# A change to a kernel

A Trainium2 kernel in Tile for eight cores. Each change is traced through the code before it is run; then its result is given, and at the end why.

## The inputs

From the reference program:

~~~python
D_MODEL = 1024
BATCH = 1
SEQ = 1024
DEPTH = 1
CHUNK = 64
D_MIX = D_MODEL
SB_HEADS = 8
SB_HEAD_DIM = 64
D_SB = SB_HEADS * SB_HEAD_DIM
CONV_GROUPS = 8
D_CONV = D_MIX - D_SB
CONV_WIDTH = 3
Q_BLOCK = 128
D_IN_PROJ = 3 * D_SB + 3 * D_CONV
PEER_HEADS = 8
N_KEYS = 128
N_EXPERTS = N_KEYS * N_KEYS
D_KEY = 256
D_HALF = D_KEY // 2
TOPK_HALF = 16
TOPK = 16
TOKEN_BLOCK = 128
EPS = 1e-6
kernel_name = "hymba_stickbreak_shortconv_peer_block"
_drawn_inputs = setup_float32
def setup_float32(seed: int = 0) -> dict:
    key = jax.random.key(0)
    ks = jax.random.split(key, 16)
    f32 = jnp.float32
    def gain(k, n):
        return (1.0 + 0.02 * jax.random.normal(k, (DEPTH, n))).astype(f32)
    return {
        "x": jax.random.normal(ks[0], (BATCH, SEQ, D_MODEL), f32),
        "norm1_g": gain(ks[1], D_MODEL),
        "w_in": jax.random.normal(ks[2], (DEPTH, D_MODEL, D_IN_PROJ), f32) * D_MODEL ** -0.5,
        "q_norm_g": gain(ks[3], SB_HEAD_DIM),
        "k_norm_g": gain(ks[4], SB_HEAD_DIM),
        "conv_w": jax.random.normal(ks[5], (DEPTH, CONV_WIDTH, D_CONV), f32) * CONV_WIDTH ** -0.5,
        "sb_out_g": gain(ks[6], D_SB),
        "conv_out_g": gain(ks[7], D_CONV),
        "w_out": jax.random.normal(ks[8], (DEPTH, D_MIX, D_MODEL), f32) * D_MIX ** -0.5,
        "norm2_g": gain(ks[9], D_MODEL),
        "peer_w_q": jax.random.normal(ks[10], (DEPTH, D_MODEL, PEER_HEADS * D_KEY), f32) * D_MODEL ** -0.5,
        "peer_sub_keys": jax.random.normal(ks[11], (DEPTH, 2, N_KEYS, D_HALF), f32) * D_HALF ** -0.5,
        "peer_u": jax.random.normal(ks[12], (DEPTH, N_EXPERTS, D_MODEL), f32) * D_MODEL ** -0.5,
        "peer_v": jax.random.normal(ks[13], (DEPTH, N_EXPERTS, D_MODEL), f32) * 0.5,
    }
def setup_float32(seed=0):
    import zlib
    import numpy as np
    out = dict(_drawn_inputs(seed))
    spreads = {}
    factors = {'q_norm_g': 11.161,
     'k_norm_g': 15.521,
     'conv_out_g': 2.81,
     'sb_out_g': 5.178,
     'norm2_g': 3.55}
    for name, (base, spread) in spreads.items():
        noise = np.random.default_rng([zlib.crc32(name.encode()), seed]).standard_normal(out[name].shape)
        drawn = base * np.exp(spread * noise) if base else spread * noise
        out[name] = __import__('jax').numpy.asarray(drawn.astype(out[name].dtype))
    for name, factor in factors.items():
        out[name] = (out[name] * factor).astype(out[name].dtype)
    return out
def setup_inputs():
    return {k: jnp.asarray(v).astype(jnp.bfloat16) for k, v in setup_float32(0).items()}
~~~

## The kernel

This version passes the check below.

~~~python
from concourse import mybir, bass
AF = mybir.ActivationFunctionType
OP = mybir.AluOpType
AX = mybir.AxisListType
BF = mybir.dt.bfloat16
F16 = mybir.dt.float16
F32 = mybir.dt.float32
I32 = mybir.dt.int32
GROUPS = [list(range(8))]
EPS = 1e-6
KB = 1024
NH = 2
TH = 512
TO = 64
BIG = 1.0e30
def input_shard_spec():
    cores = ("core_a", "core_b", "hbm")
    return {"peer_u": (None, cores, None), "peer_v": (None, cores, None)}
def kernel(tc, ins, outs):
    nc = tc.nc
    pid = nc.sync.partition_id()
    pida = nc.scalar.partition_id()
    x = ins["x"][0]
    out = outs[0][0]
    E = mybir.EngineType
    big_cm = tc.sbuf_pool(name="big", bufs=1)
    nrm_cm = tc.sbuf_pool(name="nrm", bufs=1)
    ps_cm = tc.psum_pool(name="ps", bufs=8)
    with big_cm as big, nrm_cm as nrm, ps_cm as psp:
        def bt(shape, dt, off, name):
            return big.tile(shape, dt, name=name, offset=off)
        turn = {}
        def rt(shape, dt, offs, name):
            turn[name] = turn.get(name, -1) + 1
            return bt(shape, dt, offs[turn[name] % len(offs)], name)
        def ps(shape=(128, 512), dt=F32, name="b", tag="b"):
            return psp.tile(list(shape), dt, name=name, tag=tag, bufs=3 if tag == "u" else 5)
        def bcast(dst, src, **kw):
            with tc.collective(replica_groups=GROUPS, shared_outs=[dst], sems=1) as cc:
                (r,) = cc.sems
                inc = cc.remote_dma_broadcast_einops(dst, src, remote_sem=r, **kw)
                cc.wait_inc(r, inc, acquire=[dst])
        g1t = nrm.tile([8, 128], BF, name="g1t")
        nc.scalar.dma_start(out=g1t[:], in_=ins["norm1_g"][0].rearrange("(a p) -> a p", p=128))
        xT = bt([128, 8, 1024], BF, 112 * KB, "xT")
        wraw = bt([128, 8, 6, 64], BF, 144 * KB, "wraw")
        wi = ins["w_in"][0].rearrange("(a p) (g c) -> p a g c", p=128, g=6)
        for d in range(8):
            nc.scalar.dma_start(out=wraw[:, d], in_=wi[:, d, :, bass.ds(pida * 64, 64)])
            nc.sync.dma_start_transpose(out=xT[:, d, :], in_=x[:, d * 128:(d + 1) * 128])
        gt = nrm.tile([28, 128], BF, name="gt")
        nc.vector.memset(gt[:], 0.0)
        nc.sync.dma_start(out=gt[16:17, 0:64], in_=ins["q_norm_g"][:, :])
        nc.sync.dma_start(out=gt[17:18, 0:64], in_=ins["k_norm_g"][:, :])
        nc.sync.dma_start(out=gt[17:20, 64:128], in_=ins["conv_w"][0][:, bass.ds(pid * 64, 64)])
        kT = nrm.tile([128, 2, 128], BF, name="keysT")
        for j in range(2):
            nc.sync.dma_start_transpose(out=kT[:, j, :], in_=ins["peer_sub_keys"][0, j])
        UT = [bt([128, 8, 1024], BF, 16 * KB * e, f"UT{e}") for e in range(2)]
        def load_u(e, d):
            nc.sync.dma_start_transpose(out=UT[e][:, d, :],
                                        in_=ins["peer_u"][0][e * 1024:(e + 1) * 1024, d * 128:(d + 1) * 128])
        wout = bt([128, 8, 1024], BF, 32 * KB, "wout")
        for r in range(8):
            load_u(0, r)
            if r == 0:
                nc.sync.dma_start(out=gt[0:8, :], in_=ins["norm2_g"][0].rearrange("(a p) -> a p", p=128))
                nc.sync.dma_start(out=gt[8:16, 0:64], in_=ins["sb_out_g"][0].rearrange("(a p) -> a p", p=64))
                nc.sync.dma_start(out=gt[8:16, 64:128], in_=ins["conv_out_g"][0].rearrange("(a p) -> a p", p=64))
            if r % 2 == 1:
                for half in range(2):
                    nc.sync.dma_start(out=wout[half * 64:half * 64 + 64, r - 1:r + 1],
                                      in_=ins["w_out"][0][half * 512 + (r - 1) * 64:half * 512 + (r + 1) * 64, :].rearrange("(r p) d -> p r d", p=64))
        xoT = []
        for h in range(NH):
            t = bt([128, 8, TO], BF, (144 + h) * KB, f"xoT{h}")
            nc.sync.dma_start(out=t[:], in_=xT[:, :, bass.ds(pid * TO + h * TH, TO)])
            xoT.append(t)
        wq = nrm.tile([128, 8, 256], BF, name="wq")
        ones = nrm.tile([128, 128], BF, name="ones")
        nc.vector.memset(ones[:], 1.0)
        blk = nrm.tile([128, 128], BF, name="blk")
        nc.vector.memset(blk[:], 0.0)
        nc.vector.memset(blk[0:64, 0:64], 1.0)
        nc.vector.memset(blk[64:128, 64:128], 1.0)
        idb = nrm.tile([128, 128], BF, name="idb")
        nc.gpsimd.affine_select(out=idb[:], in_=ones[:], pattern=[[1, 128]], base=0,
                                channel_multiplier=-1, compare_op=OP.is_equal, fill=0.0)
        tri = nrm.tile([128, 128], BF, name="tri")
        nc.gpsimd.affine_select(out=tri[:], in_=ones[:], pattern=[[-1, 128]], base=0,
                                channel_multiplier=1, compare_op=OP.is_gt, fill=0.0)
        hid = nrm.tile([128, 128], BF, name="hid")
        nc.gpsimd.tensor_tensor(hid[:], tri[:], idb[:], op=OP.add)
        nc.gpsimd.tensor_scalar(hid[:], hid[:], -BIG, None, op0=OP.mult)
        idf = nrm.tile([128, 128], F32, name="idf")
        nc.gpsimd.tensor_copy(idf[:], idb[:])
        iot = nrm.tile([128, 128], I32, name="iot")
        nc.gpsimd.iota(iot[:], pattern=[[1, 128]], base=0, channel_multiplier=0)
        iotc = nrm.tile([128, 50], I32, name="iotc")
        segs = []
        off = 0
        for a in range(8):
            nb = 16 // (a + 1)
            segs.append((a, off, nb))
            nc.gpsimd.iota(iotc[:, off:off + nb], pattern=[[1, nb]], base=a * 16, channel_multiplier=0)
            off += nb
        nc.gpsimd.iota(iotc[:, off:off + 8], pattern=[[16, 8]], base=8 * 16, channel_multiplier=0)
        tail_off = off
        iotm = nrm.tile([128, 128, 16], BF, name="iotm")
        nc.gpsimd.tensor_copy(iotm[:], iot[:].unsqueeze(2).to_broadcast([128, 128, 16]))
        sel = nrm.tile([128, 4, 128], BF, name="sel")
        nc.gpsimd.memset(sel[:], 0.0)
        def fill_sel():
            nc.vector.tensor_reduce(out=sel[:, 0, 0:16], in_=idb[:].rearrange("p (r i) -> p i r", i=16), axis=AX.X, op=OP.max)
            for m in range(1, 4):
                nc.vector.tensor_copy(sel[:, m, 32 * m:32 * m + 16], sel[:, 0, 0:16])
        epsc = nrm.tile([128, 1], F32, name="epsc")
        nc.vector.memset(epsc[:], EPS)
        pre = nrm.tile([128, 1], F32, name="pre")
        nc.scalar.activation(pre[:], epsc[:], AF.Sqrt)
        warm = ps(name="warm", tag="u")
        for _ in range(9):
            nc.tensor.matmul(warm[:], ones[:], ones[:, 0:1].to_broadcast([128, 512]), start=True, stop=True)
        g1p = ps([128, 8], BF, "g1p", "u")
        nc.tensor.transpose(g1p[:], g1t[:], idb[0:8, 0:8])
        g1c = nrm.tile([128, 8], F32, name="g1c")
        nc.vector.tensor_copy(g1c[:], g1p[:])
        N2 = [slice(0, 512), slice(512, 1024)]
        pj = [[ps(name=f"pj{g}{n}", tag="b" if n == 0 else "u") for n in range(2)] for g in range(3)]
        pcs = ps([128, 2, 4, 4], F32, name="pc")
        pc = [pcs[:, 0], pcs[:, 1]]
        wg = [bt([128, 384], F16, (96 + d) * KB, f"wg{d}") for d in range(8)]
        sq = [bt([128, 1024], BF, (160 + 2 * d) * KB, f"sq{d}") for d in range(8)]
        for d in range(8):
            with tc.high_priority():
                nc.vector.tensor_scalar(wg[d][:], wraw[:, d].rearrange("p g c -> p (g c)"), g1c[:, d:d + 1], None, op0=OP.mult)
            nc.vector.tensor_tensor(sq[d][:], xT[:, d, :], xT[:, d, :], op=OP.mult)
            if d % 2 == 1:
                nc.vector.tensor_tensor(sq[d][:], sq[d][:], sq[d - 1][:], op=OP.add)
        for n in range(2):
            for d in range(8):
                for g in range(3):
                    nc.tensor.matmul(pj[g][n][:], wg[d][:, g * 128:(g + 1) * 128], xT[:, d, N2[n]],
                                     start=(d == 0), stop=(d == 7))
            for j in range(4):
                for d in range(1, 8, 2):
                    c = n * 512 + j * 128
                    nc.tensor.matmul(pc[n][:, j, 0:1], sq[d][:, c:c + 128], ones[:, 0:1], start=(d == 1), stop=(d == 7))
        gp = ps([128, 28], BF, "gp")
        nc.tensor.transpose(gp[:], gt[:], idb[0:28, 0:28])
        gc = nrm.tile([128, 28], F32, name="gc")
        nc.vector.tensor_copy(gc[:], gp[:])
        gqk = nrm.tile([128, 1], F32, name="gqk")
        nc.vector.scalar_tensor_tensor(gqk[0:64], gc[0:64, 16:17], 8.0, gc[0:64, 17:18], op0=OP.mult, op1=OP.mult)
        H = slice(64, 128)
        L = slice(0, 64)
        f = []
        for n in range(2):
            o4 = 48 * KB + 8 * KB * n
            f.append(dict(
                sqk=bt([128, 512], BF, (182 + n) * KB, f"sqk{n}"),
                rr=nrm.tile([128, 3, 4], F32, name=f"rr{n}"),
                rk=nrm.tile([128, 4], F32, name=f"rk{n}"),
                wide=bt([128, 4, 2, 64], F32, o4, f"wide{n}"),
                qf=bt([64, 512], F32, o4 + 2 * KB, f"qf{n}"),
                iv=bt([64, 512], F32, o4 + 4 * KB, f"iv{n}"),
                iv2=bt([64, 512], F32, o4 + 6 * KB, f"ivq{n}"),
                q=bt([64, 512], F16, (176 + n) * KB, f"qT{n}"),
                k=bt([64, 512], F16, (178 + n) * KB, f"kN{n}"),
                vx=bt([128, 512], BF, (180 + n) * KB, f"vx{n}"),
                bc=bt([128, 512], BF, (150 + n) * KB, f"bc{n}"),
                v=bt([128, 4, 64], BF, 116 * KB + 512 * n, f"vs{n}"),
                u0=bt([128, 512], F32, 160 * KB + 8 * KB * n, f"u0{n}"),
                u=bt([128, 514], F32, 162 * KB + 8 * KB * n, f"uu{n}"),
                y=bt([128, 512], F32, 164 * KB + 8 * KB * n + 512, f"y{n}"),
                mixed=bt([128, TH], BF, (114 + n) * KB, f"mixed{n}")))
        mixed = [f[n]["mixed"] for n in range(2)]
        def squares(n):
            t = f[n]
            nc.scalar.activation(t["sqk"][:], pj[0][n][:], AF.Square)
            for j in range(4):
                nc.tensor.matmul(pc[n][:, j, 1:3], t["sqk"][:, j * 128:(j + 1) * 128], blk[:, 0:128:64], start=True, stop=True)
            nc.scalar.copy(t["vx"][:], pj[1][n][:])
            nc.vector.tensor_copy(t["k"][:], pj[0][n][H])
        def norms(n):
            t = f[n]
            rr = t["rr"]
            nc.vector.tensor_scalar(rr[:, 0], pc[n][:, :, 0], 1.0 / 1024, EPS, op0=OP.mult, op1=OP.add)
            for i in (1, 2):
                nc.vector.scalar_tensor_tensor(rr[:, i], rr[:, 0], 64 * EPS, pc[n][:, :, i], op0=OP.mult, op1=OP.add)
            if n == 0:
                nc.scalar.activation(rr[:], rr[:], AF.Sqrt)
                nc.vector.reciprocal(rr[:], rr[:])
            else:
                m = nrm.tile([128, 3, 4], F32, name="nt")
                a = nrm.tile([128, 3, 4], F32, name="na")
                nc.vector.tensor_copy(m[:], rr[:])
                nc.vector.tensor_scalar(a[:].bitcast(I32), m[:].bitcast(I32), 1, None, op0=OP.logical_shift_right)
                nc.vector.tensor_scalar(rr[:].bitcast(I32), a[:].bitcast(I32), -1.0, float(0x5F375A86), op0=OP.mult, op1=OP.add)
                for _ in range(3):
                    nc.vector.tensor_tensor(a[:], rr[:], rr[:], op=OP.mult)
                    nc.vector.scalar_tensor_tensor(a[:], a[:], -0.5, m[:], op0=OP.mult, op1=OP.mult)
                    nc.vector.scalar_tensor_tensor(rr[:], a[:], 1.5, rr[:], op0=OP.add, op1=OP.mult)
            wide = t["wide"]
            nc.vector.tensor_copy(wide[:], rr[:, 0:2].rearrange("p i j -> p j i").unsqueeze(3).to_broadcast([128, 4, 2, 64]))
            nc.vector.tensor_scalar(t["rk"][:], rr[:, 2], -1.0, None, op0=OP.mult)
            row = ps(name="row")
            for j in range(4):
                nc.tensor.matmul(row[:, j * 128:(j + 1) * 128], wide[:, j].rearrange("p i c -> p (i c)"), idf[:], start=True, stop=True)
            nc.scalar.activation(t["qf"][:], pj[0][n][L], AF.Identity, scale=gqk[L])
            nc.vector.tensor_tensor(t["q"][:], t["qf"][:], row[H], op=OP.mult)
            nc.scalar.copy(t["bc"][:], pj[2][n][:])
            vp = ps([128, 4, 64], BF, "vp")
            for j in range(4):
                nc.tensor.transpose(vp[:, j, :], t["vx"][L, j * 128:(j + 1) * 128], idb[0:64, 0:64])
            nc.scalar.copy(t["iv"][:], row[L])
            nc.scalar.activation(t["iv2"][:], row[L], AF.Square)
            nc.vector.tensor_tensor(t["v"][:], vp[:], rr[:, 0].unsqueeze(2).to_broadcast([128, 4, 64]), op=OP.mult)
        def conv_a(n):
            t = f[n]
            u = t["u"]
            nc.vector.tensor_tensor(t["u0"][H], t["vx"][H], t["bc"][H], op=OP.mult)
            nc.vector.tensor_tensor(u[H, 2:514], t["u0"][H], t["iv2"][:], op=OP.mult)
            if n == 0:
                nc.gpsimd.memset(u[H, 0:2], 0.0)
            else:
                nc.gpsimd.tensor_copy(u[H, 0:2], f[0]["u"][H, 512:514])
            nc.scalar.activation(t["y"][H], u[H, 2:514], AF.Identity, scale=gc[H, 19:20])
            nc.vector.tensor_tensor(t["u0"][H], t["bc"][L], t["iv"][:], op=OP.mult)
        def conv_b(n):
            t = f[n]
            u, y = t["u"], t["y"]
            nc.vector.scalar_tensor_tensor(y[H], u[H, 1:513], gc[H, 18:19], y[H], op0=OP.mult, op1=OP.add)
            nc.vector.scalar_tensor_tensor(y[H], u[H, 0:512], gc[H, 17:18], y[H], op0=OP.mult, op1=OP.add)
            nc.vector.tensor_tensor(t["mixed"][H, :], y[H], t["u0"][H], op=OP.mult)
        l2 = [bt([128, 512], F32, (96 + 2 * j) * KB, f"l2{j}") for j in range(8)]
        def attention(q, between=None):
            nj = 4 * q + 4
            S = None
            cols = {}
            for g in range(nj - 4, -1, -4):
                zs = {}
                for j in range(g + 3, g - 1, -1):
                    c0 = max(0, 128 * j - 512 * q)
                    N = 512 - c0
                    cols[j] = (c0, N)
                    diag = j >= 4 * q
                    z = ps(name="z")
                    nc.tensor.matmul(z[:, :N], f[j // 4]["k"][:, (j % 4) * 128:(j % 4) * 128 + 128], f[q]["q"][:, c0:512],
                                     start=True, stop=not diag)
                    if diag:
                        nc.tensor.matmul(z[:, 0:128], idb[:], hid[:], start=False, stop=True)
                    zs[j] = z
                for j in range(g + 3, g - 1, -1):
                    c0, N = cols[j]
                    z = zs[j]
                    sp = rt([128, 512], F16, [128 * KB, 129 * KB, 118 * KB, 119 * KB], "sp")
                    nc.scalar.activation(sp[:, c0:512], z[:, :N], AF.Softplus, scale=f[j // 4]["rr"][:, 2, j % 4:j % 4 + 1])
                    nc.scalar.activation(l2[j][:, :N], z[:, :N], AF.Softplus, scale=f[j // 4]["rk"][:, j % 4:j % 4 + 1])
                    C = ps(name="C")
                    nc.tensor.matmul(C[:, :N], tri[:], sp[:, c0:512], start=True, stop=(S is None))
                    if S is not None:
                        nc.tensor.matmul(C[:, c0p - c0:N], ones[:], S[:, c0p:512], start=False, stop=True)
                    if j > 0:
                        S2 = rt([128, 512], BF, [131 * KB, 132 * KB, 133 * KB], "S")
                        if S is None:
                            nc.vector.tensor_copy(S2[:, c0:512], sp[:, c0:512])
                        else:
                            if c0p > c0:
                                nc.vector.tensor_copy(S2[:, c0:c0p], sp[:, c0:c0p])
                            nc.vector.tensor_tensor(S2[:, c0p:512], sp[:, c0p:512], S[:, c0p:512], op=OP.add)
                        S = S2
                        c0p = c0
                    nc.vector.tensor_tensor(l2[j][:, :N], l2[j][:, :N], C[:, :N], op=OP.add)
                    if between and j == 2:
                        between()
            o = ps(name="o")
            for j in range(nj):
                c0, N = cols[j]
                a = rt([128, 512], BF, [134 * KB, 135 * KB, 130 * KB], "a")
                nc.scalar.activation(a[:, c0:512], l2[j][:, :N], AF.Exp, scale=-1.0)
                nc.tensor.matmul(o[0:64, c0:512], f[j // 4]["v"][:, j % 4, :], a[:, c0:512], start=(j == 0), stop=(j == nj - 1))
            return o
        def attend(q, o):
            nc.vector.tensor_copy(mixed[q][0:64, :], o[0:64, :])
        gob = nrm.tile([128, 8, TO], BF, name="gob")
        nc.gpsimd.tensor_copy(gob[:], gc[:, 8:16].unsqueeze(2).to_broadcast([128, 8, TO]))
        h2T = [bt([128, 8, 8, TO], BF, (64 + 8 * h) * KB, f"h2T{h}") for h in range(NH)]
        x1n = [bt([128, 1024], F32, (176 + 4 * h) * KB, f"x1n{h}") for h in range(NH)]
        x1q = bt([128, 8, 4, 32], F32, 184 * KB, "x1p")
        nc.gpsimd.memset(x1q[:], 0.0)
        x1p = [x1q, x1q]
        def post(h, while_out=None):
            t = "u" if h == 0 else "b"
            mr = bt([128, 8, TO], BF, 137 * KB, "mr")
            bcast(mr[:], mixed[h][:].rearrange("p (s t) -> p s t", s=8), rearrange="R p S t -> S p R t")
            msq = bt([128, 8, TO], BF, 138 * KB, "msq")
            nc.vector.tensor_tensor(msq[:], mr[:], mr[:], op=OP.mult)
            mp = ps(name="mp", tag=t)
            for r in range(8):
                nc.tensor.matmul(mp[:, :TO], blk[:], msq[:, r, :], start=(r == 0), stop=(r == 7))
            mg = bt([128, 8, TO], F16, 139 * KB, "mg")
            nc.vector.tensor_tensor(mg[:], mr[:], gob[:], op=OP.mult)
            im = nrm.tile([128, TO], F32, name="im")
            nc.scalar.activation(im[:], mp[:, :TO], AF.Sqrt, scale=1.0 / 512, bias=epsc[:])
            nc.vector.reciprocal(im[:], im[:])
            mn = bt([128, 8, TO], F16, 136 * KB, "mn")
            nc.vector.tensor_tensor(mn[:], mg[:], im[:].unsqueeze(1).to_broadcast([128, 8, TO]), op=OP.mult)
            xp = ps([128, 8, TO], F32, name="xp", tag=t)
            for d in range(8):
                for r in range(8):
                    nc.tensor.matmul(xp[:, d, :], wout[:, r, d * 128:(d + 1) * 128], mn[:, r, :], start=(r == 0), stop=(r == 7))
            if while_out:
                while_out()
            x1 = bt([128, 8, TO], F32, 140 * KB, "x1")
            nc.vector.tensor_tensor(x1[:], xp[:], xoT[h][:], op=OP.add)
            xs = bt([128, 8, TO], BF, 142 * KB, "xs")
            nc.vector.tensor_tensor(xs[:], x1[:], x1[:], op=OP.mult)
            np_ = ps(name="np", tag=t)
            for d in range(8):
                nc.tensor.matmul(np_[:, :TO], ones[:], xs[:, d, :], start=(d == 0), stop=(d == 7))
            xg = bt([128, 8, TO], F32, 112 * KB, "xg")
            nc.vector.tensor_tensor(xg[:], x1[:], gc[:, 0:8].unsqueeze(2).to_broadcast([128, 8, TO]), op=OP.mult)
            iv2 = nrm.tile([128, TO], F32, name="iv2")
            nc.scalar.activation(iv2[:], np_[:, :TO], AF.Sqrt, scale=1.0 / 1024, bias=epsc[:])
            nc.vector.reciprocal(iv2[:], iv2[:])
            ho = bt([128, 8, TO], BF, 143 * KB, "ho")
            nc.vector.tensor_tensor(ho[:], xg[:], iv2[:].unsqueeze(1).to_broadcast([128, 8, TO]), op=OP.mult)
            nc.gpsimd.tensor_copy(x1p[h][:, :, :, 0:16], x1[:].rearrange("p d (m i) -> p d m i", m=4))
            bcast(h2T[h][:], ho[:], repeat="R p a t -> S p R a t")
        def x1_natural(h):
            for n in range(2):
                xt = ps([128, 4, 128], F32, name="xt")
                for d in range(4):
                    nc.tensor.transpose(xt[:, d, :], x1p[h][:, n * 4 + d].rearrange("p m i -> p (m i)"), idf[:])
                nc.scalar.copy(x1n[h][:, N2[n]], xt[:].rearrange("p a b -> p (a b)"))
        prs = [None] * NH
        def router(h):
            qT = bt([128, 2, 512], F16, 144 * KB, "qT")
            enc = bt([128, 4, 2, 128], I32, 146 * KB, "enc")
            cand = bt([128, 4, 50], F32, 150 * KB, "cand")
            ra = bt([128, 4, 16, 16], BF, 151 * KB, "ra")
            rb = bt([128, 4, 16, 16], F32, 153 * KB, "rb")
            tmp = bt([128, 2, 128], F32, 157 * KB, "tmp")
            for m in range(2):
                qp = ps(name="qp")
                for d in range(8):
                    nc.tensor.matmul(qp[:], wq[:, d, m * 128:(m + 1) * 128], h2T[h][:, :, d, :], start=(d == 0), stop=(d == 7))
                nc.scalar.copy(qT[:, m, :], qp[:])
            vv = nrm.tile([128, 4, 2, 16], F32, name="vv")
            for t in range(4):
                spx = ps([128, 2, 128], F32, "spx")
                for j in range(2):
                    nc.tensor.matmul(spx[:, j, :], qT[:, j, t * 128:(t + 1) * 128], kT[:, j, :], start=True, stop=True)
                nc.vector.scalar_tensor_tensor(enc[:, t], spx[:].bitcast(I32), -128,
                                               iot[:].unsqueeze(1).to_broadcast([128, 2, 128]),
                                               op0=OP.bitwise_and, op1=OP.bitwise_or)
                for j in range(2):
                    ev = enc[:, t, j, :].bitcast(F32)
                    nc.vector.max(vv[:, t, j, 0:8], ev)
                    nc.vector.match_replace(tmp[:, j, :], vv[:, t, j, 0:8], ev, -3.0e38)
                    nc.vector.max(vv[:, t, j, 8:16], tmp[:, j, :])
            ii = nrm.tile([128, 4, 2, 16], I32, name="ii")
            nc.vector.tensor_scalar(ii[:], vv[:].bitcast(I32), 127, None, op0=OP.bitwise_and)
            ib = nrm.tile([128, 4, 2, 16], BF, name="ib")
            nc.vector.tensor_copy(ib[:], ii[:])
            for a, o, nb in segs:
                nc.vector.tensor_tensor(cand[:, :, o:o + nb], vv[:, :, 0, a:a + 1].to_broadcast([128, 4, nb]),
                                        vv[:, :, 1, 0:nb], op=OP.add)
            nc.vector.tensor_tensor(cand[:, :, tail_off:tail_off + 8], vv[:, :, 0, 8:16],
                                    vv[:, :, 1, 0:1].to_broadcast([128, 4, 8]), op=OP.add)
            ci = cand[:].bitcast(I32)
            nc.vector.scalar_tensor_tensor(ci, ci, -256, iotc[:].unsqueeze(1).to_broadcast([128, 4, 50]),
                                           op0=OP.bitwise_and, op1=OP.bitwise_or)
            top = nrm.tile([128, 4, 16], F32, name="top")
            for t in range(4):
                nc.vector.max(top[:, t, 0:8], cand[:, t, :])
                nc.vector.match_replace(tmp[:, 0, 0:50], top[:, t, 0:8], cand[:, t, :], -3.0e38)
                nc.vector.max(top[:, t, 8:16], tmp[:, 0, 0:50])
            pk = nrm.tile([128, 3, 4, 16], F32, name="pk")
            pos = nrm.tile([128, 4, 16], I32, name="pos")
            posb = nrm.tile([128, 4, 16], BF, name="posb")
            for j in range(2):
                if j == 0:
                    nc.vector.tensor_scalar(pos[:], top[:].bitcast(I32), 240, 4, op0=OP.bitwise_and, op1=OP.logical_shift_right)
                else:
                    nc.vector.tensor_scalar(pos[:], top[:].bitcast(I32), 15, None, op0=OP.bitwise_and)
                nc.vector.tensor_copy(posb[:], pos[:])
                for t in range(4):
                    nc.vector.tensor_tensor(ra[:, t], posb[:, t].unsqueeze(1).to_broadcast([128, 16, 16]),
                                            iotm[:, 0:16, :], op=OP.is_equal)
                    nc.vector.tensor_tensor(rb[:, t], ra[:, t], ib[:, t, j, :].unsqueeze(2).to_broadcast([128, 16, 16]), op=OP.mult)
                    nc.vector.tensor_reduce(out=pk[:, j, t, :], in_=rb[:, t].rearrange("p a k -> p k a"), axis=AX.X, op=OP.add)
            ex = nrm.tile([128, 4, 16], F32, name="ex")
            sm = nrm.tile([128, 4], F32, name="sm")
            nc.vector.tensor_tensor(ex[:], top[:], top[:, :, 0:1].to_broadcast([128, 4, 16]), op=OP.subtract)
            nc.scalar.activation(ex[:], ex[:], AF.Exp)
            nc.vector.tensor_reduce(out=sm[:], in_=ex[:], axis=AX.X, op=OP.add)
            nc.vector.reciprocal(sm[:], sm[:])
            nc.vector.tensor_tensor(pk[:, 2], ex[:], sm[:].unsqueeze(2).to_broadcast([128, 4, 16]), op=OP.mult)
            pkb = nrm.tile([128, 3, 4, 16], BF, name="pkb")
            nc.vector.tensor_copy(pkb[:], pk[:])
            pr = bt([16, 8, 3, TO], BF, 146 * KB, "prsend")
            for j in range(3):
                pp = ps([16, 512], BF, "pp")
                for t in range(4):
                    nc.tensor.transpose(pp[:, t * 128:(t + 1) * 128], pkb[:, j, t, :], idb[:])
                nc.scalar.copy(pr[:, :, j, :], pp[:].rearrange("k (s t) -> k s t", s=8))
            pb = nrm.tile([128, 3, TO], BF, name="pb", bufs=2)
            bcast(pb[:], pr[:], rearrange="R k S j t -> S (R k) j t")
            return pb
        Gr = [bt([128, 8, 16, TO], BF, (128 + 16 * h) * KB, f"Gr{h}") for h in range(NH)]
        def gates(h, pb):
            Gs = bt([128, 8, 16, TO], BF, 112 * KB, "Gs")
            gv = Gs[:].rearrange("p c i t -> p t (c i)")
            for c in range(TO // 16):
                ts = slice(c * 16, c * 16 + 16)
                A = bt([128, 128, 16], BF, (160 + 8 * (c % 2)) * KB, "ohA")
                B = bt([128, 128, 16], BF, (164 + 8 * (c % 2)) * KB, "ohB")
                nc.vector.tensor_tensor(A[:], iotm[:], pb[:, 0, ts].unsqueeze(1).to_broadcast([128, 128, 16]), op=OP.is_equal)
                nc.vector.tensor_tensor(B[:], iotm[:], pb[:, 1, ts].unsqueeze(1).to_broadcast([128, 128, 16]), op=OP.is_equal)
                nc.vector.tensor_tensor(B[:], B[:], pb[:, 2, ts].unsqueeze(1).to_broadcast([128, 128, 16]), op=OP.mult)
                for t4 in range(4):
                    g = ps([128, 4, 128], F32, "g")
                    for i in range(4):
                        t = t4 * 4 + i
                        nc.tensor.matmul(g[:, i, :], B[:, :, t], A[:, :, t], start=True, stop=True)
                    nc.scalar.copy(gv[:, c * 16 + t4 * 4:c * 16 + t4 * 4 + 4, :], g[:])
            bcast(Gr[h][:], Gs[:], rearrange="R p S i t -> S p R i t")
        W = [[bt([128, TH], BF, (80 + 16 * h + i) * KB, f"W{h}_{i}") for i in range(16)] for h in range(NH)]
        def up(h):
            for i in range(16):
                u = ps(name="u", tag="u")
                for d in range(8):
                    nc.tensor.matmul(u[:], UT[i // 8][:, d, (i % 8) * 128:(i % 8 + 1) * 128],
                                     h2T[h][:, :, d, :].rearrange("p r (m t) -> p m r t", t=16), start=(d == 0), stop=(d == 7))
                nc.scalar.activation(W[h][i][:], u[:], AF.Gelu)
        def weigh(h):
            for i in range(16):
                wv = W[h][i][:].rearrange("p (m r t) -> p m r t", m=4, r=8)
                nc.vector.tensor_tensor(wv, wv, Gr[h][:, :, i, :].rearrange("p r (m t) -> p m r t", t=16), op=OP.mult)
        def part_tile(h, m):
            return bt([128, 1024], BF, (64 + 2 * m) * KB, f"part{h}{m}")
        def down(h, m, V, part):
            for n in range(2):
                yp = ps(name=f"yp{n}", tag="u")
                for i in range(16):
                    nc.tensor.matmul(yp[:], W[h][i][:, m * 128:(m + 1) * 128], V[i // 4][:, i % 4, N2[n]],
                                     start=(i == 0), stop=(i == 15))
                if n == 0:
                    nc.scalar.copy(part[:, N2[n]], yp[:])
                else:
                    nc.vector.tensor_copy(part[:, N2[n]], yp[:])
        def total(h, m, rcv, fin):
            q = slice(32 * m, 32 * m + 16)
            for n in range(2):
                fp = ps(name="fp")
                nc.tensor.matmul(fp[:], sel[:, m, :], rcv[:, N2[n]], start=True, stop=True)
                nc.vector.tensor_tensor(fin[q, N2[n]], fp[q, :], x1n[h][q, N2[n]], op=OP.add)
        def store(h, m, fall):
            q = slice(32 * m, 32 * m + 16)
            nc.sync.dma_start(out=out[h * TH:(h + 1) * TH, :].rearrange("(r k p) d -> p k r d", p=16, k=4)[:, m], in_=fall[q])
        def second():
            norms(1)
            conv_a(1)
            conv_b(1)
        with tc.manual_schedule(engines={E.Activation, E.DVE}):
            squares(0)
            norms(0)
            o0 = attention(0, lambda: conv_a(0))
            conv_b(0)
            attend(0, o0)
            squares(1)
            post(0, second)
        nc.sync.dma_start(out=wq[:], in_=ins["peer_w_q"][0].rearrange("(a p) c -> p a c", p=128)[:, :, bass.ds(pid * 256, 256)])
        for d in range(8):
            load_u(1, d)
        o1 = attention(1)
        attend(1, o1)
        x1_natural(0)
        post(1)
        x1_natural(1)
        V = [bt([128, 4, 1024], BF, (32 + 8 * q) * KB, f"V{q}") for q in range(4)]
        vsrc = ins["peer_v"][0].rearrange("(g p) d -> p g d", p=128)
        for q in range(4):
            nc.sync.dma_start(out=V[q][:], in_=vsrc[:, q * 4:q * 4 + 4])
        fill_sel()
        pb0 = router(0)
        gates(0, pb0)
        up(0)
        pb1 = router(1)
        gates(1, pb1)
        up(1)
        weigh(0)
        weigh(1)
        part0 = bt([128, 4, 1024], BF, 64 * KB, "part0")
        rcv0 = bt([128, 4, 1024], BF, 72 * KB, "rcv0")
        for m in range(4):
            down(0, m, V, part0[:, m])
        bcast(rcv0[:], part0[:], rearrange="R (S i) m d -> S (R i) m d")
        fin0 = bt([128, 1024], BF, 16 * KB, "fin0")
        fall0 = bt([128, 8, 1024], BF, 0, "fall0")
        parts = [bt([128, 1024], BF, (18 + 2 * m) * KB, f"part1{m}") for m in range(4)]
        rcvs = [bt([128, 1024], BF, (112 + 2 * m) * KB, f"rcv1{m}") for m in range(4)]
        fins = [bt([128, 1024], BF, (120 + 2 * m) * KB, f"fin1{m}") for m in range(4)]
        fall1 = bt([128, 8, 1024], BF, 144 * KB, "fall1")
        def finish(m):
            q = slice(32 * m, 32 * m + 16)
            total(1, m, rcvs[m], fins[m])
            bcast(fall1[q], fins[m][q], repeat="R p d -> S p R d")
            store(1, m, fall1)
        for m in range(4):
            down(1, m, V, parts[m])
            bcast(rcvs[m][:], parts[m][:], rearrange="R (S i) d -> S (R i) d")
            if m == 0:
                for n in range(2):
                    fp = ps(name="fp")
                    for k in range(4):
                        nc.tensor.matmul(fp[:], sel[:, k, :], rcv0[:, k, N2[n]], start=(k == 0), stop=(k == 3))
                    nc.vector.tensor_tensor(fin0[:, N2[n]], fp[:], x1n[0][:, N2[n]], op=OP.add)
                bcast(fall0[:], fin0[:], repeat="R p d -> S p R d")
                for k in range(4):
                    store(0, k, fall0)
            else:
                finish(m - 1)
        finish(3)
~~~

## The check

Each version is built for the chip and then run in the instruction-level simulator with its race detector on. The run must end, and the outputs must be finite and agree with the reference within bounds. A version can fail by a data race, a semaphore race, a deadlock, NaN or inf, wrong values, a read of memory that it has not written, or a refusal by the build. The simulator fills memory that was never written with NaN and refuses most reads of bytes that still belong to an earlier tile. Tile gives a tile its slot at its first write; tiles of one tag take their slots in the order in which the code first writes them, while other ready work may be reordered; a deadlock over slots is found when the kernel is built.

## Change 1, to the kernel above

~~~diff
--- before.py
+++ after.py
@@ -119,39 +119,43 @@
         pre = nrm.tile([128, 1], F32, name="pre")
         nc.scalar.activation(pre[:], epsc[:], AF.Sqrt)
         warm = ps(name="warm", tag="u")
-        for _ in range(9):
-            nc.tensor.matmul(warm[:], ones[:], ones[:, 0:1].to_broadcast([128, 512]), start=True, stop=True)
-        g1p = ps([128, 8], BF, "g1p", "u")
-        nc.tensor.transpose(g1p[:], g1t[:], idb[0:8, 0:8])
-        g1c = nrm.tile([128, 8], F32, name="g1c")
-        nc.vector.tensor_copy(g1c[:], g1p[:])
         N2 = [slice(0, 512), slice(512, 1024)]
         pj = [[ps(name=f"pj{g}{n}", tag="b" if n == 0 else "u") for n in range(2)] for g in range(3)]
         pcs = ps([128, 2, 4, 4], F32, name="pc")
         pc = [pcs[:, 0], pcs[:, 1]]
-        wg = [bt([128, 384], F16, (96 + d) * KB, f"wg{d}") for d in range(8)]
-        sq = [bt([128, 1024], BF, (160 + 2 * d) * KB, f"sq{d}") for d in range(8)]
-        for d in range(8):
-            with tc.high_priority():
-                nc.vector.tensor_scalar(wg[d][:], wraw[:, d].rearrange("p g c -> p (g c)"), g1c[:, d:d + 1], None, op0=OP.mult)
-            nc.vector.tensor_tensor(sq[d][:], xT[:, d, :], xT[:, d, :], op=OP.mult)
-            if d % 2 == 1:
-                nc.vector.tensor_tensor(sq[d][:], sq[d][:], sq[d - 1][:], op=OP.add)
-        for n in range(2):
-            for d in range(8):
-                for g in range(3):
-                    nc.tensor.matmul(pj[g][n][:], wg[d][:, g * 128:(g + 1) * 128], xT[:, d, N2[n]],
-                                     start=(d == 0), stop=(d == 7))
+        wg = [bt([128, 384], F16, (64 + d) * KB, f"wg{d}") for d in range(8)]
+        sq = [bt([128, 1024], BF, (80 + 2 * d) * KB, f"sq{d}") for d in range(8)]
+        g1c = nrm.tile([128, 8], F32, name="g1c")
+        gc = nrm.tile([128, 28], F32, name="gc")
+        gqk = nrm.tile([128, 1], F32, name="gqk")
+        def project(n, d):
+            for g in range(3):
+                nc.tensor.matmul(pj[g][n][:], wg[d][:, g * 128:(g + 1) * 128], xT[:, d, N2[n]],
+                                 start=(d == 0), stop=(d == 7))
+        def column_squares(n):
             for j in range(4):
                 for d in range(1, 8, 2):
                     c = n * 512 + j * 128
                     nc.tensor.matmul(pc[n][:, j, 0:1], sq[d][:, c:c + 128], ones[:, 0:1], start=(d == 1), stop=(d == 7))
-        gp = ps([128, 28], BF, "gp")
-        nc.tensor.transpose(gp[:], gt[:], idb[0:28, 0:28])
-        gc = nrm.tile([128, 28], F32, name="gc")
-        nc.vector.tensor_copy(gc[:], gp[:])
-        gqk = nrm.tile([128, 1], F32, name="gqk")
-        nc.vector.scalar_tensor_tensor(gqk[0:64], gc[0:64, 16:17], 8.0, gc[0:64, 17:18], op0=OP.mult, op1=OP.mult)
+        def load_phase():
+            for _ in range(6):
+                nc.tensor.matmul(warm[:], ones[:], ones[:, 0:1].to_broadcast([128, 512]), start=True, stop=True)
+            g1p = ps([128, 8], BF, "g1p", "b")
+            nc.tensor.transpose(g1p[:], g1t[:], idb[0:8, 0:8])
+            nc.vector.tensor_copy(g1c[:], g1p[:])
+            for d in range(8):
+                nc.vector.tensor_scalar(wg[d][:], wraw[:, d].rearrange("p g c -> p (g c)"), g1c[:, d:d + 1], None, op0=OP.mult)
+                nc.vector.tensor_tensor(sq[d][:], xT[:, d, :], xT[:, d, :], op=OP.mult)
+                if d % 2 == 1:
+                    nc.vector.tensor_tensor(sq[d][:], sq[d][:], sq[d - 1][:], op=OP.add)
+                project(0, d)
+                if 1 <= d <= 5:
+                    project(1, d - 1)
+            column_squares(0)
+            gp = ps([128, 28], BF, "gp")
+            nc.tensor.transpose(gp[:], gt[:], idb[0:28, 0:28])
+            nc.vector.tensor_copy(gc[:], gp[:])
+            nc.vector.scalar_tensor_tensor(gqk[0:64], gc[0:64, 16:17], 8.0, gc[0:64, 17:18], op0=OP.mult, op1=OP.mult)
         H = slice(64, 128)
         L = slice(0, 64)
         f = []
@@ -169,18 +173,18 @@
                 k=bt([64, 512], F16, (178 + n) * KB, f"kN{n}"),
                 vx=bt([128, 512], BF, (180 + n) * KB, f"vx{n}"),
                 bc=bt([128, 512], BF, (150 + n) * KB, f"bc{n}"),
-                v=bt([128, 4, 64], BF, 116 * KB + 512 * n, f"vs{n}"),
+                v=bt([128, 4, 64], BF, 72 * KB + 512 * n, f"vs{n}"),
                 u0=bt([128, 512], F32, 160 * KB + 8 * KB * n, f"u0{n}"),
                 u=bt([128, 514], F32, 162 * KB + 8 * KB * n, f"uu{n}"),
                 y=bt([128, 512], F32, 164 * KB + 8 * KB * n + 512, f"y{n}"),
-                mixed=bt([128, TH], BF, (114 + n) * KB, f"mixed{n}")))
+                mixed=bt([128, TH], BF, (73 + n) * KB, f"mixed{n}")))
         mixed = [f[n]["mixed"] for n in range(2)]
         def squares(n):
             t = f[n]
             nc.scalar.activation(t["sqk"][:], pj[0][n][:], AF.Square)
             for j in range(4):
                 nc.tensor.matmul(pc[n][:, j, 1:3], t["sqk"][:, j * 128:(j + 1) * 128], blk[:, 0:128:64], start=True, stop=True)
-            nc.scalar.copy(t["vx"][:], pj[1][n][:])
+            nc.scalar.activation(t["qf"][:], pj[0][n][L], AF.Identity, scale=gqk[L])
             nc.vector.tensor_copy(t["k"][:], pj[0][n][H])
         def norms(n):
             t = f[n]
@@ -188,45 +192,41 @@
             nc.vector.tensor_scalar(rr[:, 0], pc[n][:, :, 0], 1.0 / 1024, EPS, op0=OP.mult, op1=OP.add)
             for i in (1, 2):
                 nc.vector.scalar_tensor_tensor(rr[:, i], rr[:, 0], 64 * EPS, pc[n][:, :, i], op0=OP.mult, op1=OP.add)
+            nc.scalar.activation(rr[:], rr[:], AF.Sqrt)
+            nc.vector.reciprocal(rr[:], rr[:])
             if n == 0:
-                nc.scalar.activation(rr[:], rr[:], AF.Sqrt)
-                nc.vector.reciprocal(rr[:], rr[:])
-            else:
-                m = nrm.tile([128, 3, 4], F32, name="nt")
-                a = nrm.tile([128, 3, 4], F32, name="na")
-                nc.vector.tensor_copy(m[:], rr[:])
-                nc.vector.tensor_scalar(a[:].bitcast(I32), m[:].bitcast(I32), 1, None, op0=OP.logical_shift_right)
-                nc.vector.tensor_scalar(rr[:].bitcast(I32), a[:].bitcast(I32), -1.0, float(0x5F375A86), op0=OP.mult, op1=OP.add)
-                for _ in range(3):
-                    nc.vector.tensor_tensor(a[:], rr[:], rr[:], op=OP.mult)
-                    nc.vector.scalar_tensor_tensor(a[:], a[:], -0.5, m[:], op0=OP.mult, op1=OP.mult)
-                    nc.vector.scalar_tensor_tensor(rr[:], a[:], 1.5, rr[:], op0=OP.add, op1=OP.mult)
+                nc.scalar.activation(pre[:], epsc[:], AF.Softplus)
+            nc.scalar.copy(t["vx"][:], pj[1][n][:])
+            nc.scalar.copy(t["bc"][:], pj[2][n][:])
             wide = t["wide"]
             nc.vector.tensor_copy(wide[:], rr[:, 0:2].rearrange("p i j -> p j i").unsqueeze(3).to_broadcast([128, 4, 2, 64]))
             nc.vector.tensor_scalar(t["rk"][:], rr[:, 2], -1.0, None, op0=OP.mult)
+        def scaled(n):
+            t = f[n]
+            wide = t["wide"]
             row = ps(name="row")
             for j in range(4):
                 nc.tensor.matmul(row[:, j * 128:(j + 1) * 128], wide[:, j].rearrange("p i c -> p (i c)"), idf[:], start=True, stop=True)
-            nc.scalar.activation(t["qf"][:], pj[0][n][L], AF.Identity, scale=gqk[L])
             nc.vector.tensor_tensor(t["q"][:], t["qf"][:], row[H], op=OP.mult)
-            nc.scalar.copy(t["bc"][:], pj[2][n][:])
             vp = ps([128, 4, 64], BF, "vp")
             for j in range(4):
                 nc.tensor.transpose(vp[:, j, :], t["vx"][L, j * 128:(j + 1) * 128], idb[0:64, 0:64])
             nc.scalar.copy(t["iv"][:], row[L])
             nc.scalar.activation(t["iv2"][:], row[L], AF.Square)
-            nc.vector.tensor_tensor(t["v"][:], vp[:], rr[:, 0].unsqueeze(2).to_broadcast([128, 4, 64]), op=OP.mult)
+            nc.vector.tensor_tensor(t["u0"][H], t["vx"][H], t["bc"][H], op=OP.mult)
+            nc.vector.tensor_tensor(t["v"][:], vp[:], t["rr"][:, 0].unsqueeze(2).to_broadcast([128, 4, 64]), op=OP.mult)
         def conv_a(n):
             t = f[n]
             u = t["u"]
-            nc.vector.tensor_tensor(t["u0"][H], t["vx"][H], t["bc"][H], op=OP.mult)
             nc.vector.tensor_tensor(u[H, 2:514], t["u0"][H], t["iv2"][:], op=OP.mult)
             if n == 0:
                 nc.gpsimd.memset(u[H, 0:2], 0.0)
             else:
                 nc.gpsimd.tensor_copy(u[H, 0:2], f[0]["u"][H, 512:514])
-            nc.scalar.activation(t["y"][H], u[H, 2:514], AF.Identity, scale=gc[H, 19:20])
             nc.vector.tensor_tensor(t["u0"][H], t["bc"][L], t["iv"][:], op=OP.mult)
+        def conv_tap(n):
+            t = f[n]
+            nc.scalar.activation(t["y"][H], t["u"][H, 2:514], AF.Identity, scale=gc[H, 19:20])
         def conv_b(n):
             t = f[n]
             u, y = t["u"], t["y"]
@@ -234,7 +234,7 @@
             nc.vector.scalar_tensor_tensor(y[H], u[H, 0:512], gc[H, 17:18], y[H], op0=OP.mult, op1=OP.add)
             nc.vector.tensor_tensor(t["mixed"][H, :], y[H], t["u0"][H], op=OP.mult)
         l2 = [bt([128, 512], F32, (96 + 2 * j) * KB, f"l2{j}") for j in range(8)]
-        def attention(q, between=None):
+        def attention(q, fill=lambda: None, before_exp=lambda: None):
             nj = 4 * q + 4
             S = None
             cols = {}
@@ -251,10 +251,11 @@
                     if diag:
                         nc.tensor.matmul(z[:, 0:128], idb[:], hid[:], start=False, stop=True)
                     zs[j] = z
+                    fill()
                 for j in range(g + 3, g - 1, -1):
                     c0, N = cols[j]
                     z = zs[j]
-                    sp = rt([128, 512], F16, [128 * KB, 129 * KB, 118 * KB, 119 * KB], "sp")
+                    sp = rt([128, 512], F16, [128 * KB, 129 * KB, 75 * KB, 76 * KB], "sp")
                     nc.scalar.activation(sp[:, c0:512], z[:, :N], AF.Softplus, scale=f[j // 4]["rr"][:, 2, j % 4:j % 4 + 1])
                     nc.scalar.activation(l2[j][:, :N], z[:, :N], AF.Softplus, scale=f[j // 4]["rk"][:, j % 4:j % 4 + 1])
                     C = ps(name="C")
@@ -272,19 +273,24 @@
                         S = S2
                         c0p = c0
                     nc.vector.tensor_tensor(l2[j][:, :N], l2[j][:, :N], C[:, :N], op=OP.add)
-                    if between and j == 2:
-                        between()
+            before_exp()
             o = ps(name="o")
-            for j in range(nj):
+            aa = {}
+            for j in range(nj - 1, -1, -1) if q == 0 else range(nj):
                 c0, N = cols[j]
-                a = rt([128, 512], BF, [134 * KB, 135 * KB, 130 * KB], "a")
+                a = rt([128, 512], BF, [134 * KB, 135 * KB, 130 * KB, 77 * KB], "a")
                 nc.scalar.activation(a[:, c0:512], l2[j][:, :N], AF.Exp, scale=-1.0)
-                nc.tensor.matmul(o[0:64, c0:512], f[j // 4]["v"][:, j % 4, :], a[:, c0:512], start=(j == 0), stop=(j == nj - 1))
+                aa[j] = a
+                if q == 1:
+                    nc.tensor.matmul(o[0:64, c0:512], f[j // 4]["v"][:, j % 4, :], a[:, c0:512], start=(j == 0), stop=(j == nj - 1))
+            if q == 0:
+                for j in range(nj):
+                    c0, N = cols[j]
+                    nc.tensor.matmul(o[0:64, c0:512], f[0]["v"][:, j, :], aa[j][:, c0:512], start=(j == 0), stop=(j == nj - 1))
             return o
         def attend(q, o):
             nc.vector.tensor_copy(mixed[q][0:64, :], o[0:64, :])
         gob = nrm.tile([128, 8, TO], BF, name="gob")
-        nc.gpsimd.tensor_copy(gob[:], gc[:, 8:16].unsqueeze(2).to_broadcast([128, 8, TO]))
         h2T = [bt([128, 8, 8, TO], BF, (64 + 8 * h) * KB, f"h2T{h}") for h in range(NH)]
         x1n = [bt([128, 1024], F32, (176 + 4 * h) * KB, f"x1n{h}") for h in range(NH)]
         x1q = bt([128, 8, 4, 32], F32, 184 * KB, "x1p")
@@ -460,23 +466,40 @@
         def store(h, m, fall):
             q = slice(32 * m, 32 * m + 16)
             nc.sync.dma_start(out=out[h * TH:(h + 1) * TH, :].rearrange("(r k p) d -> p k r d", p=16, k=4)[:, m], in_=fall[q])
-        def second():
-            norms(1)
-            conv_a(1)
-            conv_b(1)
-        with tc.manual_schedule(engines={E.Activation, E.DVE}):
+        rest = [(1, d, g) for d in range(5, 8) for g in range(3)]
+        def project_rest(k):
+            for _ in range(min(k, len(rest))):
+                n, d, g = rest.pop(0)
+                nc.tensor.matmul(pj[g][n][:], wg[d][:, g * 128:(g + 1) * 128], xT[:, d, N2[n]], start=(d == 0), stop=(d == 7))
+        with tc.manual_schedule(engines={E.Activation, E.DVE, E.PE}):
+            load_phase()
+            nc.gpsimd.tensor_copy(gob[:], gc[:, 8:16].unsqueeze(2).to_broadcast([128, 8, TO]))
             squares(0)
+            project_rest(2)
             norms(0)
-            o0 = attention(0, lambda: conv_a(0))
-            conv_b(0)
+            project_rest(3)
+            scaled(0)
+            project_rest(1)
+            conv_a(0)
+            def before_exp():
+                project_rest(9)
+                column_squares(1)
+                conv_tap(0)
+                conv_b(0)
+            o0 = attention(0, lambda: None, before_exp)
             attend(0, o0)
             squares(1)
-            post(0, second)
+            post(0, lambda: norms(1))
         nc.sync.dma_start(out=wq[:], in_=ins["peer_w_q"][0].rearrange("(a p) c -> p a c", p=128)[:, :, bass.ds(pid * 256, 256)])
         for d in range(8):
             load_u(1, d)
-        o1 = attention(1)
-        attend(1, o1)
+        with tc.manual_schedule(engines={E.Activation}):
+            scaled(1)
+            conv_a(1)
+            conv_tap(1)
+            conv_b(1)
+            o1 = attention(1)
+            attend(1, o1)
         x1_natural(0)
         post(1)
         x1_natural(1)
~~~

### Trace

1. Hunks, in order.
 - Load phase: warm-up becomes 6 matmuls; `g1p` moves from tag "u" to "b"; `wg` goes to 64+d KB, `sq` to 80+2d KB; projections of half 1 are split; `high_priority` goes.
 - `v` goes to 72 KB, `mixed` to 73 and 74 KB.
 - `squares` now makes `qf`; `norms` makes `vx` and `bc`, with Sqrt for both halves; `scaled`, `conv_tap` are new.
 - `attention`: `sp` slots 75, 76 KB; fourth `a` slot 77 KB; for q=0 the exponents come first, matmuls afterwards; `before_exp`.
 - `gob` moves behind `load_phase`.
 - The tail: manual order now covers PE in the first block; a second block covers Activation only.

2. SBUF map. `xT` is 8*1024*2 = 16 KiB at 112–128. It now stays live into attention(0), because `project_rest` reads `xT[:, d, N2[n]]`. Does anything first written before that read sit in 112–128? `mixed`, `v` and two `sp` slots were there and have left. `xg` at 112–114 is first written in post(0), after `before_exp` has emptied `rest`. The other reader of `xT` is the `xoT` DMA, which waits for `wraw` (144–150) to be released by `wg[7]`; nothing on that path needs `xg`. No cycle there.

3. The new region 64–96 KB. `wg`: 768 bytes each, 64 to 71.75. `v`: 4*64*2 = 512 bytes at 72.0 and 72.5. `mixed` 73–75, `sp` 75–77, `a` 77–78, `sq` 80–96. These are disjoint. Later tiles: `h2T0` 64–72, `h2T1` 72–80, `W[0]` 80–96. `h2T0` is first written by the last broadcast of post(0); `wg` is last read in `project_rest(9)` before the exponents of attention(0). `h2T1` comes at the end of post(1), whose input `mr` is the broadcast of `mixed[1]`, itself after `o1`, which reads `v` and `a`. `W[0]` is written in `up(0)`, far after `column_squares(1)`.

4. A peer writes `h2T` on this core, so local order alone is not enough. Is the destination claimed? `shared_outs=[dst]` and `acquire=[dst]` make it a shared output of the collective. The same helper already fills `rcv0` over old `h2T1` bytes and `fall0` over `UT0`, so earlier owners of a broadcast target are a case that its interface covers. The wiring of the ready signal itself is not printed.

5. PSUM tag "b", 5 slots, by first write: `g1p`, `pj00`, `pj10`, `pj20`, `pcs`, `gp`, `row`, `vp`, z3..z0, C3... `gp` is the sixth and needs `g1p`, freed by the `g1c` copy long before. `row` and `vp` use slots freed by the `gc` copy, by `squares(0)` (`sqk`, `qf`, `k` read `pj00`) or by `vx`/`bc` in `norms(0)`.
 `pcs` stays live until `norms(1)`, so four slots remain. The four z tiles all stand before any softplus in the code, and fit beside `pcs` once both `row` and `vp` are gone: `row` is read by `q`, `iv`, `iv2`, `vp` by `v`, all in `scaled(0)`, ahead in DVE and ACT order. So 1 + 4 = 5 fits exactly. C3 needs z3 freed, which the two softplus calls for j=3 do; they wait on no C. C2 takes z2's or C3's slot. It closes with no room spare but no cycle.

6. Tag "u", 3 slots: `warm`, `pj01`, `pj11`, `pj21`, then `mp`, `xp`, `np` of post(0). `pj21` waits for `warm`, which ends with its six matmuls ahead on PE. Can `mp` be stuck, since `vx` and `bc` of half 1 are now copied only in `norms(1)`, inside post(0)? `squares(1)` frees `pj01` (`sqk`, `qf`, `k`), so `mp` takes it. `xp` needs another slot while `pj11`, `pj21` are held: `mp` is read by the `im` Sqrt, which stands before `xp`, and `xp` needs `im` through `mn` anyhow. `np_` comes after `while_out()` and `x1`. With DVE, ACT and PE all in code order there is no backward wait.

7. Projection counts. `load_phase` calls `project(1, d-1)` for d=1..5, so d=0..4 of half 1. `rest` holds d=5,6,7 times 3 = 9. The calls take 2, 3, 1 and then min(9, 3) = 3: all 9, with `stop` at d=7. Each of the open groups has its own bank, so one group's start does not clear another's bits.

8. The `pcs` bank. By the Trainium skill's PSUM page, a `first_mm` clears written bits over the whole bank, not data. Is a group open when another starts? `column_squares(0)` runs each j to d=7 before the next; `squares(0)` matmuls are single; `column_squares(1)` follows on PE, then `squares(1)`. MATMULs run in program order. `norms(0)` reads columns 0..2 of `pc[0]` before; the data of finished groups survives in any case. DVE reads and PE writes of this bank are tracked by Tile.

9. attention(0) exponents. j=3,2,1,0 take 134, 135, 130, 77 KB: four distinct live tiles, then matmuls j=0..3. The start, j=0, has c0=0 and covers all 512 columns of `o`; later ones accumulate in narrower ranges. j=3 writes `a[:, 384:512]`, and the same range is read. attention(1) rotates on from slot 134 with each matmul following its exponent.

10. Moved reads. `qf` in `squares` needs `gqk`, written at the end of `load_phase`. `gob` reads `gc` after its copy. `u0 = vx*bc` in `scaled` follows both copies in `norms`; `conv_a` then reads `u0` and overwrites it with `bc[L]*iv`; `conv_tap` reads `u[H, 2:514]` after `conv_a`; `conv_b` reads `u[H, 0:2]`, which GpSimd fills. For n=1 it copies `f[0]["u"][H, 512:514]`, still live at 162 KB. `scaled` uses `t["rr"]`, not a missing local. The second write to `pre` is an unused Softplus value of 1e-6, finite.

11. Operand rules. `g1p` as a bf16 transpose output under "b" has 8 columns, an even unit-step run. Inputs of `u0*iv2` start at partitions 64 and 0, different quadrants; the Trainium skill's VectorE page names the hang, and Tile makes the later instructions wait outside a critical section. Sqrt plus reciprocal for half 1 gives the same quantity as the removed Newton loop, so values hold.

12. Second block: ACT in order `iv`, `iv2`, `y`, softplus pairs, exponents. Tag "b" order `row`, `vp`, z7..z4, C7..C4, z3..z0, C3..C0, `o`, then `xt`; `pcs` is gone after `norms(1)`. Each C's release hangs on DVE, which is free, and no ACT instruction waits on a later one.

13. Weighing: no fault was found. The riskiest access is the set of four z tiles beside the held `pcs`, closed by `nc.vector.tensor_tensor(t["v"][:], vp[:], ...)` and the `q`, `iv` and `iv2` reads that free `vp` and `row`. The residual risk is a slot deadlock under the fixed PE order. The forecast is a pass.

Verdict before the run: it passes the check (chance of passing: 82 in 100).

### Result

The version passed the check.

## Why change 1 passed

A near version deadlocked:

~~~text
concourse.bass_interp.DeadlockException: Deadlock detected!
Tile uu0_237 (needed by I-435, InstMemset from kernel.py::223) is waiting for a slot of tag 'offset=165888 bytes=2080 bufs=1 align_bytes=32' of pool 'big' (bufs=1); live tiles on the bytes of that tag's free slots: sq1_214.
Tile vs0_235 (needed by I-432, InstTensorTensor from kernel.py::217) is waiting for a slot of tag 'offset=118784 bytes=512 bufs=1 align_bytes=32' of pool 'big' (bufs=1); live tiles on the bytes of that tag's free slots: xT_109.
[cut]
~~~

From that version to this one (the hunks that bear on the fault; 3 others are left out):

~~~diff
--- before.py
+++ after.py
@@ -124,6 +124,6 @@
         pcs = ps([128, 2, 4, 4], F32, name="pc")
         pc = [pcs[:, 0], pcs[:, 1]]
-        wg = [bt([128, 384], F16, (96 + d) * KB, f"wg{d}") for d in range(8)]
-        sq = [bt([128, 1024], BF, (160 + 2 * d) * KB, f"sq{d}") for d in range(8)]
+        wg = [bt([128, 384], F16, (64 + d) * KB, f"wg{d}") for d in range(8)]
+        sq = [bt([128, 1024], BF, (80 + 2 * d) * KB, f"sq{d}") for d in range(8)]
         g1c = nrm.tile([128, 8], F32, name="g1c")
         gc = nrm.tile([128, 28], F32, name="gc")
@@ -174,9 +174,9 @@
                 vx=bt([128, 512], BF, (180 + n) * KB, f"vx{n}"),
                 bc=bt([128, 512], BF, (150 + n) * KB, f"bc{n}"),
-                v=bt([128, 4, 64], BF, 116 * KB + 512 * n, f"vs{n}"),
+                v=bt([128, 4, 64], BF, 72 * KB + 512 * n, f"vs{n}"),
                 u0=bt([128, 512], F32, 160 * KB + 8 * KB * n, f"u0{n}"),
                 u=bt([128, 514], F32, 162 * KB + 8 * KB * n, f"uu{n}"),
                 y=bt([128, 512], F32, 164 * KB + 8 * KB * n + 512, f"y{n}"),
-                mixed=bt([128, TH], BF, (114 + n) * KB, f"mixed{n}")))
+                mixed=bt([128, TH], BF, (73 + n) * KB, f"mixed{n}")))
         mixed = [f[n]["mixed"] for n in range(2)]
         def squares(n):
@@ -256,5 +256,5 @@
                     c0, N = cols[j]
                     z = zs[j]
-                    sp = rt([128, 512], F16, [128 * KB, 129 * KB, 118 * KB, 119 * KB], "sp")
+                    sp = rt([128, 512], F16, [128 * KB, 129 * KB, 75 * KB, 76 * KB], "sp")
                     nc.scalar.activation(sp[:, c0:512], z[:, :N], AF.Softplus, scale=f[j // 4]["rr"][:, 2, j % 4:j % 4 + 1])
                     nc.scalar.activation(l2[j][:, :N], z[:, :N], AF.Softplus, scale=f[j // 4]["rk"][:, j % 4:j % 4 + 1])
~~~

The version holds because `project_rest(9)` and `column_squares(1)` stand in `before_exp`, late in a fixed PE order, yet nothing that must be written earlier now lies on the bytes they read.

The rule comes from the code and the message: a tile with a fixed `offset` gets its bytes only when every live tile on them is released.

In the near version `sq[1]` lay at 162 KB, where `u` of half 0 lies (165888 bytes is 162 KB), and `vs0` lay at 116 KB (118784) inside `xT`, 112–128 KB. The message names both pairs: `uu0_237` against `sq1_214`, `vs0_235` against `xT_109`. `sq[1]` is released by `column_squares(1)` and `xT`'s last PE reads are in `project_rest(9)`. Both stand on PE behind attention(0)'s z and C matmuls. The z tiles need `vp` freed, which the write of `v` does, and later DVE adds queue behind `v` and `conv_a`, so the wait is a ring.

The same ring likely held for other pairs that the cut message does not show: the third and fourth `sp` at 118 and 119 KB over `xT`, and `l2[3]` at 102–104 KB over `wg[7]` at 103 KB. The earlier `project_rest` calls have by then finished with `wg[6]`, since only the three matmuls of d=7 are left for `before_exp`.

Now `sq` is at 80–96 KB, `wg` 64–72, `v` 72–73, `sp` 75–77: all apart.

In the kernel before change 1 those reads stood ahead of attention in the code, and the old offsets passed.

On a chip. No chip run of this version is shown, and a pass in the simulator leaves that open.

The trace in hindsight. The forecast was right. Steps 2 and 3 decided it: they saw that `project_rest` keeps `xT` live into attention(0) and that `v` and two `sp` slots had left 112–128 KB. Step 2 calls the `xoT` DMA the other reader of `xT`, though the `sq` products read it too; they all stand in `load_phase`, so nothing turns on it.

The trace placed `sq` and `wg` without asking why they moved: it never set `sq` against the convolution tiles at 160–176 KB, nor `wg` against `l2` at 96–112 KB, so half of the ring went unexamined. Step 4 rested on ready-signal wiring that is not printed. The pass settles, for the simulator, the slot-deadlock doubt of steps 5 and 13.

To carry over. When a change moves matmuls later in a fixed PE order, list every operand tile they now keep alive, and check that no tile first written before them, on an engine they wait for, has an offset on those bytes.
